# A change to a kernel

A Trainium2 kernel in Tile. Each change is traced through the code before it is run; then its result is given, and at the end why.

## The inputs

From the reference program:

~~~python
D_MODEL = 1024
BATCH = 1
SEQ = 512
DEPTH = 1
DEC_BATCH = 8
DEC_SEQ = 4
PAST_LEN = 2048
PAGE_SIZE = 128
A_HEADS = 8
A_KV = 2
A_REP = A_HEADS // A_KV
A_HD = 64
CMP_BLOCK = 32
CMP_STRIDE = 16
SEL_BLOCK = 64
TOP_N = 16
WINDOW = 512
Q_BLOCK = 128
N_BUCKETS = 32
MAX_DIST = 2048
M_HEADS = 4
M_HD = 128
M_CHUNK = 64
G_HEADS = 4
G_HD = 128
G_CHUNK = 64
CONV_W = 4
W_A = A_HEADS * A_HD
W_M = M_HEADS * M_HD
W_G = G_HEADS * G_HD
N_BRANCH = 3
EPS = 1e-6
NEG = -1e30
IN_SPLITS = (
    ('a_q', W_A),
    ('a_kv', 3 * 2 * A_KV * A_HD),
    ('a_gate', A_HEADS * 3),
    ('a_z', W_A),
    ('m_qkv', 3 * W_M),
    ('m_if', 2 * M_HEADS),
    ('m_o', W_M),
    ('m_z', W_M),
    ('g_qkv', 3 * W_G),
    ('g_ab', 2 * G_HEADS),
    ('g_z', W_G),
    ('merge', N_BRANCH * D_MODEL),
)
N_IN = sum(w for _, w in IN_SPLITS)
kernel_name = 'hybrid_nsa_mlstm_gdn_step'
~~~

The reference program's inputs, by name, type and shape:

~~~text
x_prompt: float32 [1, 512, 1024]
x_sample: float32 [8, 4, 1024]
cache_cmp_kv: float32 [1, 160, 128, 2, 2, 64]
cache_sel_kv: float32 [1, 160, 128, 2, 2, 64]
cache_win_kv: float32 [1, 8, 512, 2, 2, 64]
state_mlstm_C: float32 [1, 8, 4, 128, 128]
state_mlstm_n: float32 [1, 8, 4, 128]
state_mlstm_m: float32 [1, 8, 4]
state_gdn_S: float32 [1, 8, 4, 128, 128]
state_gdn_conv: float32 [1, 8, 3, 1536]
page_table: int32 [8, 16]
norm_g: float32 [1, 1024]
w_in: float32 [1, 1024, 9512]
a_qn: float32 [1, 64]
a_kn: float32 [1, 3, 64]
a_cmp_wk: float32 [1, 2, 32, 64, 64]
a_cmp_wv: float32 [1, 2, 32, 64, 64]
rel_bias: float32 [32, 8]
m_bi: float32 [1, 4]
m_bf: float32 [1, 4]
m_hn: float32 [1, 128]
g_conv: float32 [1, 4, 1536]
g_A_log: float32 [1, 4]
g_dt_bias: float32 [1, 4]
g_hn: float32 [1, 128]
w_branch: float32 [1, 3, 512, 1024]
w_out: float32 [1, 1024, 1024]
~~~

## The kernel

This version passes the check below. Parts that the changes do not touch are left out, as marked.

~~~python
import math
from contextlib import ExitStack, contextmanager
import numpy as np
import concourse.bass as bass
import concourse.tile as tile
from concourse import mybir
from concourse._compat import with_exitstack
F32 = mybir.dt.float32
R32 = mybir.dt.float32r
I32 = mybir.dt.int32
AF = mybir.ActivationFunctionType
ALU = mybir.AluOpType
AX = mybir.AxisListType
PSUM = bass.MemoryType.PSUM
DRAM = bass.MemoryType.DRAM
D = 1024
T = 512
NB = 8
NT = 4
NS = NB * NT
N = T + NS
HF = N // 2
QT = N // 4
# ... lines 24 to 30 left out
A2 = 4096
# ... lines 32 to 36 left out
LOW = 100000
# ... lines 38 to 46 left out
def _col_order():
# ... lines 48 to 55 left out
    cols = list(misc)
# ... lines 57 to 74 left out
def _consts():
# ... lines 76 to 95 left out
    lt = (p % 32)[:, None] < i32[None]
# ... lines 97 to 117 left out
    nm = np.zeros((128, 2, 32))
# ... lines 119 to 135 left out
    for t in range(4):
# ... lines 137 to 142 left out
        bb = _bucket(np.concatenate([dsel, dwin, dnew, dcmp]))
# ... lines 144 to 149 left out
def _layout(i):
# ... lines 151 to 155 left out
    cols = np.array(_col_order())
# ... lines 157 to 215 left out
def tile_step(ctx: ExitStack, tc: tile.TileContext, A, O):
# ... lines 217 to 221 left out
    pj = pool("pj", 2, space=PSUM)
    psa = ExitStack()
    pa, pc = [psa.enter_context(tc.tile_pool(name=n, bufs=b, space=PSUM)) for n, b in (("pa", 4), ("pc", 2))]
    dr = pool("dr", 1, space=DRAM)
    ctr = {}
    def nm(base):
        ctr[base] = ctr.get(base, 0) + 1
        return f"{base}_{ctr[base]}"
    def cpt(name, shape, dt=F32):
        return cp.tile(shape, dt, tag=name, name=name)
    arena = cpt("arena", [128, AC])
    B2, B3 = A1 + 1, A1 + A2 + 2
    tiles = [(B3, arena)]
    holes = [(B3, AC)]
    def lend(o, t, w):
        tiles.append((o, t))
        holes.insert(0, (o, w))
        holes.sort()
# ... lines 240 to 242 left out
    class Reg:
        def __init__(self, cols, end=False):
            if end:
                i = max(i for i, (o, w) in enumerate(holes) if w >= cols)
                o, w = holes[i]
                holes[i] = (o, w - cols)
                self.o, self.w, self.u = o + w - cols, cols, 0
                return
            for i, (o, w) in enumerate(holes):
                if w >= cols:
                    holes[i] = (o + cols, w - cols)
                    self.o, self.w, self.u = o, cols, 0
                    return
            raise ValueError(f"arena: {cols} columns in {holes}")
        def cols(self, a, b):
            o, t = max((x for x in tiles if x[0] <= self.o), key=lambda x: x[0])
            return t[:, self.o - o + a:self.o - o + b]
        def t(self, *shape):
            w = math.prod(shape)
            if self.u + w > self.w:
                raise ValueError(f"region of {self.w} columns: {self.u} + {w}")
            a = self.cols(self.u, self.u + w)
            self.u += w
            if len(shape) == 1:
                return a
            k = "abcd"[:len(shape)]
            return a.rearrange("p (" + " ".join(k) + ") -> p " + " ".join(k), **{c: n for c, n in zip(k, shape)})
        def ring(self, n, *shape):
            ts_ = [self.t(*shape) for _ in range(n)]
            st = [0]
            def nxt():
                st[0] += 1
                return ts_[(st[0] - 1) % n]
            return nxt
        def free(self):
            holes.append((self.o, self.w))
            holes.sort()
            out = []
            for o, w in holes:
                if out and out[-1][0] + out[-1][1] == o:
                    out[-1] = (out[-1][0], out[-1][1] + w)
                else:
                    out.append((o, w))
            holes[:] = [h for h in out if h[1]]
    def pat(shape=(128, 512)):
        return pa.tile(list(shape), F32, tag="pa", name=nm("pa"))
# ... lines 289 to 291 left out
    def C(name, *shape):
        o, w = _CI[name]
        a = cst[:, o:o + w]
        if shape:
            pat_ = "p (" + " ".join("abcd"[:len(shape)]) + ") -> p " + " ".join("abcd"[:len(shape)])
            a = a.rearrange(pat_, **{"abcd"[k]: shape[k] for k in range(len(shape))})
        return a
    ident = C('ident')
    def tr(out, in_):
        k = in_.shape[0]
        nc.tensor.transpose(out, in_, ident[:k, :k])
# ... lines 303 to 306 left out
    X = Reg(8 * N + 2 * N + N)
# ... lines 308 to 311 left out
    id32r = rp.tile([128, 32], R32, tag="id32r", name="id32r")
# ... lines 313 to 335 left out
        nc.scalar.copy(out=wh[:, :k, :], in_=wr[:, :k, :])
# ... lines 337 to 343 left out
            p = pj.tile([128, HF], F32, tag="pj", name=nm("pj"))
# ... lines 345 to 353 left out
        for _ in gemm_steps(wt, mh, ml, k, sink, rot):
# ... lines 355 to 359 left out
    def proj(j, sink):
# ... lines 361 to 371 left out
    pss = pat()
# ... lines 373 to 401 left out
    nc.scalar.copy(out=rb[:, :T], in_=pb)
# ... lines 403 to 406 left out
        nc.scalar.copy(out=xh[:, k, :], in_=xn)
# ... lines 408 to 460 left out
    zd = dr.tile([3, 4, 128, N], F32, tag="zd", name="zd")
# ... lines 462 to 468 left out
    def za_tile(t):
        z = yield from silu2(J_AZ + t)
        nc.gpsimd.dma_start(out=zd[0, t], in_=z)
    def zg_tile(t):
        z = yield from silu2(J_GZ + t)
        nc.gpsimd.dma_start(out=zd[2, t], in_=z)
    def zm_tile(t):
# ... lines 476 to 486 left out
    queue = []
    job = []
# ... lines 489 to 494 left out
    def fill(n):
        while n > 0 and (job or queue):
            while len(job) < AHEAD and queue:
                prime()
            try:
                n -= not next(job[0][1])
            except StopIteration:
                job.pop(0)
    @contextmanager
    def low(n=LOW):
        p = tc.cur_priority
        tc.cur_priority = p + n
        yield
        tc.cur_priority = p
# ... lines 509 to 543 left out
    nc.scalar.copy(out=cl[Lr], in_=gp[32:36, :])
# ... lines 545 to 590 left out
    gs = dr.tile([9, 4, N], F32, tag="gs", name="gs")
# ... lines 592 to 614 left out
    gpk = cpt("gpk", [128, 4, 2, 8])
    pk = pat()
    for c in range(8):
        for h2 in range(2):
            nc.tensor.matmul(pk[h2 * 64:(h2 + 1) * 64, c * 36:(c + 1) * 36], lhsT=gq[:, c * 64:(c + 1) * 64],
                             rhs=ident[:36, :36], start=True, stop=True)
    for h2 in range(2):
        hs = slice(h2 * 64, h2 * 64 + 64)
# ... lines 623 to 628 left out
    KV_ = Reg(12 * N + 2 * QT, True)
    vTt = [KV0.t(N), KV_.t(N), KV_.t(N)]
    rwr, sqr = KV_.ring(7, N), KV_.ring(3, N)
# ... lines 632 to 634 left out
    pss = pc.tile([128, 512], F32, tag="pc", name="pss")
    def sums(ps, lhsT, sq, s, first, last):
        for q in range(s.start // QT, s.stop // QT):
            nc.tensor.matmul(ps[32 * q:32 * q + 32, :QT], lhsT=lhsT, rhs=sq[:, q * QT:q * QT + QT], start=first, stop=last)
# ... lines 639 to 664 left out
    lend(0, tp.tile([128, A1], F32, tag="low", name="low"), A1)
    lps = ExitStack()
    lend(B2, lps.enter_context(tc.tile_pool(name="lp", bufs=1)).tile([128, A2], F32, tag="low2", name="low2"), A2)
    KVR, KVR2 = Reg(1024), Reg(3072)
    NA = Reg(6 * N + 2 * 5 * 128 + 128 + 32 + 128 + 512)
    kTt = [KV0.t(N), NA.t(N), NA.t(N)]
    qT = [NA.t(N) for r in range(4)]
    def rsq(ps, scale, bias, v):
        nc.vector.tensor_scalar(out=v[:, 0], in0=ps[:, :QT], scalar1=scale, scalar2=bias, op0=ALU.mult, op1=ALU.add)
        nc.scalar.activation(out=v[:, 1], in_=v[:, 0], func=AF.Sqrt)
        nc.vector.reciprocal(out=v[:, 0], in_=v[:, 1])
        for q in range(4):
            r, c = slice(32 * q, 32 * q + 32), slice(q * QT, q * QT + QT)
            nc.scalar.copy(out=hl_[r, 0, c], in_=v[r, 0])
            nc.vector.tensor_tensor(out=hl_[r, 1, c], in0=v[r, 0], in1=hl_[r, 0, c].bitcast(F32), op=ALU.subtract)
    def spread(p, lt, h):
        for k in range(2):
            nc.tensor.matmul(p[:, :HF], lhsT=lt, rhs=hl_[:, k, h * HF:h * HF + HF], start=(k == 0), stop=(k == 1))
# ... lines 683 to 687 left out
    for t in range(7):
        dst = kTt[t] if t < 3 else qT[t - 3]
# ... lines 690 to 702 left out
        nc.scalar.copy(out=vtm[b][:, :4, :], in_=p.rearrange("p (a b) -> p a b", b=128))
# ... lines 704 to 736 left out
    for src, d in ((RBt.rearrange("p b r -> p (b r)"), rb2), (V(VREL, 8), vr2)):
        nc.scalar.copy(out=d[:, 0, :], in_=src)
        nc.vector.tensor_tensor(out=d[:, 1, :], in0=src, in1=d[:, 0, :].bitcast(F32), op=ALU.subtract)
    for k in range(2):
        nc.scalar.copy(out=hl_[:32, k, :512], in_=ohp_[:32, k * 512:k * 512 + 512])
# ... lines 742 to 744 left out
        nc.scalar.copy(out=btt[:8, k, 544 - 544 * k:1056 - 544 * k], in_=p[:8, :])
# ... lines 746 to 748 left out
        nc.scalar.copy(out=hl_[:, k, :w], in_=ohs_[:, c:c + w])
# ... lines 750 to 752 left out
        nc.scalar.copy(out=bias[:, c:c + w], in_=p[:, :w])
# ... lines 754 to 769 left out
        for j, (w_, src) in enumerate(zip(wkv, (kTt[0], vTt[0]))):
# ... lines 771 to 780 left out
    nc.scalar.copy(out=kc[:, :31], in_=p[:, :31])
# ... lines 782 to 835 left out
    last_ld = [None, None, None]
    def cmp_set(S):
        acc = pc.tile([128, 512], F32, tag="pc", name=nm("cacc"))
# ... lines 839 to 915 left out
        oc = pc.tile([128, 512], F32, tag="pc", name=nm("oc"))
# ... lines 917 to 970 left out
        last_ld[2] = nc.scalar.copy(out=t, in_=p.rearrange("p (s r) -> p s r", s=4))
# ... lines 972 to 984 left out
        acc = pc.tile([128, 512], F32, tag="pc", name=nm("sacc"))
# ... lines 986 to 1033 left out
        acc = pc.tile([128, 512], F32, tag="pc", name=nm("wacc"))
# ... lines 1035 to 1059 left out
    pa, pc, pg = pool("pa2", 3, space=PSUM), pool("pc2", 1, space=PSUM), pool("pg", 2, space=PSUM)
    def pgt():
        return pg.tile([128, 512], F32, tag="pg", name=nm("pg"))
# ... lines 1063 to 1065 left out
    ks_ = ExitStack()
# ... lines 1067 to 1077 left out
    PC = Reg(2 * (512 + 32))
    PS = Reg(2 * 3 * 512)
    ptc = [None, None]
    for g in range(2):
        tcb, sc_, pc_ = PS.t(512), PS.t(512), PS.t(4, 4, 32)
# ... lines 1083 to 1108 left out
        nc.scalar.copy(out=ptc[g], in_=p)
    PS.free()
    PR = Reg(4 * 512 + 5 * 512 + 7 * 512 + 2 * 512 + 8 * 8)
# ... lines 1112 to 1118 left out
    def att(r, trp):
        acc = pc.tile([128, 512], F32, tag="pc", name=nm("pacc"))
# ... lines 1121 to 1127 left out
        for i in range(4):
# ... lines 1129 to 1131 left out
            for b in (1, 2):
                ps = [pat() for g in range(2)]
# ... lines 1134 to 1162 left out
        nc.scalar.copy(out=ost, in_=acc)
# ... lines 1164 to 1178 left out
    ML_ = Reg(1536 + 512 + 2 * 512 + 4 * 132 + 512 + 2 * 4 * 132 + 512 + 16 * 4, True)
# ... lines 1180 to 1183 left out
    dn, rec, ssq, rst = [ML_.t(16) for _ in range(4)]
# ... lines 1185 to 1191 left out
    for c in range(4):
# ... lines 1193 to 1196 left out
        nc.sync.dma_start(out=mb, in_=bc1(gs[1][:, cs], 128))
        if c:
            qt = qtr()
            nc.sync.dma_start(out=qt, in_=bc1(gs[2][:, cs], 128))
            for h in range(4):
                nc.gpsimd.tensor_tensor(out=qt[:, h, :], in0=qt[:, h, :], in1=mc[:, h, :], op=ALU.mult)
        p = pgt()
        for h in range(4):
            nc.tensor.matmul(p[:, h * 128:h * 128 + 128], lhsT=mc[:, 4 + h, :], rhs=mc[:, h, :], start=True, stop=True)
        for h in range(4):
            nc.vector.scalar_tensor_tensor(out=e[:, h, :], in0=mb[:, h, :], scalar=gtm[:, c, h:1 + h], in1=C('mtri'),
                                           op0=ALU.subtract, op1=ALU.max)
        nc.scalar.activation(out=e, in_=e, func=AF.Exp, scale=-1.0)
        nc.vector.tensor_tensor(out=e, in0=e, in1=p.rearrange("p (h t) -> p h t", h=4), op=ALU.mult)
        p = pgt()
        for h in range(4):
            tr(p[:, h * 128:h * 128 + 128], mc[:, 4 + h, :])
        nc.vector.tensor_tensor(out=kw, in0=p.rearrange("p (h d) -> p h d", h=4),
                                in1=gtm[:, c, 16:20].unsqueeze(2).to_broadcast([128, 4, 128]), op=ALU.mult)
        p = pgt()
        for h in range(4):
            tr(p[:, h * 128:h * 128 + 128], mc[:, 8 + h, :])
        nc.scalar.copy(out=va[:, :, :128], in_=p.rearrange("p (h d) -> p h d", h=4))
        for h0 in (0, 2):
            p = pgt()
            pv_ = p[:, :258].rearrange("p (h e) -> p h e", h=2)
            for h in (h0, h0 + 1):
                nc.tensor.matmul(pv_[:, h - h0, :], lhsT=e[:, h, :], rhs=va[:, h, :129], start=True, stop=(c == 0))
                if c:
                    nc.tensor.matmul(pv_[:, h - h0, :], lhsT=qt[:, h, :], rhs=Cp[:, h, :129], start=False, stop=True)
            i = c * 4 + h0
            nc.scalar.activation(out=dn[:, i:i + 2].unsqueeze(2), in_=pv_[:, :, 128:129], func=AF.Abs)
            nc.vector.tensor_tensor(out=dn[:, i:i + 2], in0=dn[:, i:i + 2], in1=gtm[:, c, 12 + h0:14 + h0], op=ALU.max)
            nc.vector.reciprocal(out=rec[:, i:i + 2], in_=dn[:, i:i + 2])
            nc.vector.tensor_tensor(out=hm[:, h0:h0 + 2, :], in0=pv_[:, :, :128],
                                    in1=rec[:, i:i + 2].unsqueeze(2).to_broadcast([128, 2, 128]), op=ALU.mult)
        Cn = csr()
        for h0 in (0, 2):
            p = pgt()
            pv_ = p[:, :258].rearrange("p (h e) -> p h e", h=2)
            for h in (h0, h0 + 1):
                nc.tensor.matmul(pv_[:, h - h0, :], lhsT=kw[:, h, :], rhs=va[:, h, :129], start=True, stop=True)
            if c == 0:
                nc.scalar.copy(out=Cn[:, h0:h0 + 2, :129], in_=pv_)
            else:
                for h in (h0, h0 + 1):
                    nc.vector.scalar_tensor_tensor(out=Cn[:, h, :129], in0=Cp[:, h, :129], scalar=bcol[:, 0, h, c:c + 1],
                                                   in1=pv_[:, h - h0, :], op0=ALU.mult, op1=ALU.add)
        Cp = Cn
        i4 = slice(c * 4, c * 4 + 4)
        head_norm(hm, 128, 4, ssq[:, i4], rst[:, i4], e)
        p = pgt()
        for h in range(4):
            tr(p[:, h * 128:h * 128 + 128], hm[:, h, :])
        nc.scalar.copy(out=kw, in_=p.rearrange("p (h t) -> p h t", h=4))
        nc.scalar.dma_start(out=od[1, :, :, cs].rearrange("h p n -> p h n"), in_=kw)
    nc.sync.dma_start(out=O['mCp'].rearrange("h d e -> d h e"), in_=Cp[:, :, :128])
    mnp = cpt("mnp", [128, 4])
    nc.gpsimd.tensor_copy(out=mnp.unsqueeze(2), in_=Cp[:, :, 128:129])
    nc.sync.dma_start(out=O['mnp'], in_=mnp)
    ML_.free()
    HB = NB // 2
    MS = Reg(HB * 4 * 132 + 1056 + HB * 129 + 132 + 3 * 128 + 32 * 3 + 64 + 8, True)
# ... lines 1260 to 1264 left out
    for h in range(4):
        nc.sync.dma_start(out=e_s[Hq(h)], in_=gs[1, h:h + 1, T:].to_broadcast([32, 32]))
    nc.vector.tensor_scalar(out=e_s, in0=e_s, scalar1=gS_[:, 0:1], scalar2=None, op0=ALU.subtract)
    nc.vector.tensor_tensor(out=e_s, in0=e_s, in1=C('stri'), op=ALU.max)
    nc.scalar.activation(out=e_s, in_=e_s, func=AF.Exp, scale=-1.0)
# ... lines 1270 to 1273 left out
    p = pgt()
# ... lines 1275 to 1277 left out
    p = pgt()
    for i, m in enumerate((mk_, mv_)):
# ... lines 1280 to 1283 left out
    nc.scalar.copy(out=vas[:, :128], in_=p[:, 128:256])
    po = pgt()
    for b0 in (0, HB):
# ... lines 1287 to 1294 left out
        nc.vector.tensor_tensor(out=vm, in0=vas[:, :129].unsqueeze(1).to_broadcast([128, HB, 129]),
                                in1=C('bsel')[:, b0:b0 + HB].unsqueeze(2).to_broadcast([128, HB, 129]), op=ALU.mult)
        for b in range(0, HB, 2):
            for h in range(4):
                p = pgt()
                nc.tensor.matmul(p[:, :258], lhsT=kws[Hq(h)], rhs=vm[Hq(h), b:b + 2, :].rearrange("p b e -> p (b e)"), start=True, stop=True)
                s4 = Cs[:, b:b + 2, h, :129]
                nc.gpsimd.tensor_tensor(out=s4, in0=s4, in1=bcol[:, 0, h, 4 + b0 + b:6 + b0 + b].unsqueeze(2).to_broadcast([128, 2, 129]), op=ALU.mult)
                nc.vector.tensor_tensor(out=s4, in0=s4, in1=p[:, :258].rearrange("p (b e) -> p b e", b=2), op=ALU.add)
        nc.scalar.dma_start(out=O['mCs'][b0:b0 + HB].rearrange("b h d e -> d (b h) e"),
# ... lines 1305 to 1308 left out
    nc.scalar.activation(out=s8[:, 0:1], in_=po[:, 128:129], func=AF.Abs)
    nc.vector.tensor_tensor(out=s8[:, 0:1], in0=s8[:, 0:1], in1=gS_[:, 3:4], op=ALU.max)
    nc.vector.reciprocal(out=s8[:, 1:2], in_=s8[:, 0:1])
    nc.vector.tensor_scalar(out=h_s, in0=po[:, :128], scalar1=s8[:, 1:2], scalar2=None, op0=ALU.mult)
    head_norm(h_s.unsqueeze(1), 128, 1, s8[:, 2:3], s8[:, 3:4], sq_s.unsqueeze(1))
    p = pgt()
    tr(p[:, :128], h_s)
    nc.scalar.copy(out=h_s, in_=p[:, :128])
    nc.scalar.dma_start(out=od[1, :, :, T:].rearrange("h p n -> p h n"), in_=h_s.rearrange("p (h t) -> p h t", h=4))
    nc.sync.dma_start(out=O['mns'], in_=n1)
    MS.free()
    MLq.free()
# ... lines 1321 to 1326 stand in the diff
    thr, zr, tpr = TP.ring(1, N), TP.ring(2, N), TP.ring(1, N)
    KQ = gqt[:, :4096].rearrange("p (a c q h i) -> p a c q h i", a=2, c=8, q=2, h=2)
    KQh = lambda h, q: KQ[:, h // 2, :, q, h % 2, :]
    KQs = gqt[:, 4096:].rearrange("p (h i) -> p h i", h=4)
    gvT = GV.t(4, N)
    gvf = gvT.rearrange("p h n -> p (h n)")
    gvp = gvf[:, :2048].rearrange("p (a c h i) -> p a c h i", a=2, c=8, h=2)
    gvs = gvf[:, 2048:].rearrange("p (h n) -> p h n", h=4)
    rawr, cvr = CV.ring(2, 572), CV.ring(3, 572)
    gst, gco, gcs_ = CV.t(12, NB, 3), CV.t(12, 3), CV.t(12, NB, 3)
    nc.scalar.dma_start(out=gst, in_=A['gcv'])
    cvw = V(VCONV, 48).rearrange("p (t j) -> p t j", j=4)
    def g_tile(t):
# ... lines 1340 to 1344 left out
        def sink(s, p):
            if s.start == 0:
                nc.scalar.copy(out=rw[:, 3:3 + HF], in_=p)
            else:
                nc.scalar.copy(out=rw[:, 3 + HF:515], in_=p[:, :T - HF])
                nc.vector.tensor_copy(out=rs[:, :, 3:7], in_=p[:, T - HF:].rearrange("p (b x) -> p b x", x=4))
        yield from proj_steps(J_G + t, sink)
        nc.gpsimd.tensor_copy(out=gco[:, t], in_=rw[:, 512:515])
        nc.gpsimd.tensor_copy(out=gcs_[:, t], in_=rs[:, :, 4:7])
        cv = cvr()
        nc.scalar.activation(out=cv[:, :568], in_=rw[:, :568], func=AF.Copy, scale=cvw[:, t, 0:1])
        for j in range(1, 4):
            nc.vector.scalar_tensor_tensor(out=cv[:, :568], in0=rw[:, j:j + 568], scalar=cvw[:, t, j:j + 1], in1=cv[:, :568],
                                           op0=ALU.mult, op1=ALU.add)
        th = cvr()
        nc.scalar.activation(out=th[:, :568], in_=cv[:, :568], func=AF.Tanh, scale=0.5)
        h = t % 4
        if t < 8:
            o = 64 * (t < 4)
            dp, dsm = KQh(h, int(t < 4)), KQs[:, h, o // 2:o // 2 + 32]
        else:
            dp, dsm = gvp[:, h // 2, :, h % 2, :], gvs[:, h]
        sm_ = lambda x: x[:, 515:571].rearrange("p (b x) -> p b x", x=7)[:, :, :4]
        nc.vector.scalar_tensor_tensor(out=dp, in0=th[:, :T].rearrange("p (c i) -> p c i", i=64), scalar=1.0,
# ... lines 1369 to 1412 stand in the diff
    SG = Reg(4096 + 1024 + 9 * 128 + 64 * 2 + 16)
    Sg = SG.t(NB, 4, 128)
    kM = [KM.t(4 * 256 + 32) for _ in range(2)]
    vm = SG.t(NB, 128)
    v_s, k_s, r_s, br, xs, o_s, sq_s, D_s, A_s = [SG.t(128) for _ in range(9)]
    ng_s, sc8 = SG.t(32), SG.t(8)
    for b in range(0, NB, 2):
        nc.sync.dma_start(out=Sg[:, b:b + 2].rearrange("p b h e -> p (b h) e"),
                          in_=A['gS'][b:b + 2].rearrange("b h d e -> d (b h) e"))
    for h in range(4):
        nc.sync.dma_start(out=ng_s[32 * h:32 * h + 32, :], in_=gs[5, h:h + 1, T:].to_broadcast([32, 32]))
    for q in range(2):
        nc.gpsimd.memset(kM[q], 0.0)
        for h in range(4):
            nc.gpsimd.tensor_copy(out=kM[q][:, h * 256:h * 256 + 288].rearrange("p (b x) -> p b x", x=36)[:, :, :4],
                                  in_=KQs[:, h, q * 32:q * 32 + 32].rearrange("p (b t) -> p b t", t=4))
    Dt, aTs, At = D_s[:, :32], D_s[:, 32:64], A_s[:, :32]
    nc.vector.tensor_scalar(out=Dt, in0=ng_s, scalar1=gS_[:, 5:6], scalar2=None, op0=ALU.subtract)
    nc.vector.tensor_tensor(out=Dt, in0=Dt, in1=C('stri'), op=ALU.max)
    nc.scalar.activation(out=Dt, in_=Dt, func=AF.Exp, scale=-1.0)
    p = pgt()
    for h in range(4):
        nc.tensor.matmul(p[Hq(h), :64], lhsT=KQs[:, h, 0:32], rhs=KQs[:, h, :], start=True, stop=True)
    nc.vector.tensor_tensor(out=At, in0=p[:, :32], in1=Dt, op=ALU.mult)
    nc.vector.tensor_tensor(out=At, in0=At, in1=C('sstrict'), op=ALU.mult)
    nc.vector.tensor_tensor(out=aTs, in0=p[:, 32:64], in1=Dt, op=ALU.mult)
    p = pgt()
    for h in range(4):
        nc.tensor.matmul(p[Hq(h), :128], lhsT=gvs[:, h], rhs=ident, start=True, stop=True)
    for h in range(4):
        nc.tensor.matmul(p[Hq(h), 128:256], lhsT=KQs[:, h, 0:32], rhs=ident, start=True, stop=True)
    nc.scalar.mul(out=v_s, in_=p[:, :128], mul=0.5)
    nc.vector.tensor_scalar(out=k_s, in0=p[:, 128:256], scalar1=gS_[:, 7:8], scalar2=None, op0=ALU.mult)
    p = pgt()
# ... lines 1447 to 1459 left out
    for it in range(3):
        p = pgt()
# ... lines 1462 to 1465 left out
    p = pgt()
# ... lines 1467 to 1470 left out
    p = pgt()
    tr(p[:, :128], o_s)
    nc.vector.tensor_copy(out=ogs, in_=p[:, :128].rearrange("p (h t) -> p h t", h=4))
    nc.vector.tensor_tensor(out=vm, in0=xs.unsqueeze(1).to_broadcast([128, NB, 128]),
                            in1=C('bsel').unsqueeze(2).to_broadcast([128, NB, 128]), op=ALU.mult)
    for b4 in range(0, NB, 4):
        for h in range(4):
            p = pgt()
            nc.tensor.matmul(p, lhsT=k_s[Hq(h)], rhs=vm[Hq(h), b4:b4 + 4, :].rearrange("p b e -> p (b e)"), start=True, stop=True)
            s4 = Sg[:, b4:b4 + 4, h, :]
            nc.gpsimd.tensor_tensor(out=s4, in0=s4, in1=bcol[:, 1, h, 8 + b4:12 + b4].unsqueeze(2).to_broadcast([128, 4, 128]), op=ALU.mult)
            nc.vector.tensor_tensor(out=s4, in0=s4, in1=p.rearrange("p (b e) -> p b e", b=4), op=ALU.add)
        nc.sync.dma_start(out=O['gSs'][b4:b4 + 4].rearrange("b h d e -> d (b h) e"),
                          in_=Sg[:, b4:b4 + 4].rearrange("p b h e -> p (b h) e"))
    SG.free()
    KM.free()
# ... lines 1487 to 1507 stand in the diff
        z = gzr()
# ... lines 1509 to 1628 stand in the diff
        Sn = Sr()
        for hp in range(2):
            for h2 in range(2):
                nc.tensor.matmul(pS[h2][:, hp * 128:hp * 128 + 128], lhsT=kpk[H2(h2), hp, c, :], rhs=vn[H2(h2), hp, :], start=True, stop=True)
        for hp in range(2):
            for h2 in range(2):
                h = hp * 2 + h2
                if c == 0:
                    nc.vector.tensor_copy(out=Sn[:, h, :], in_=pS[h2][:, hp * 128:hp * 128 + 128])
                else:
# ... lines 1639 to 1653 stand in the diff
                i4 = slice((c // 4 * 2 + hp) * 4, (c // 4 * 2 + hp) * 4 + 4)
                head_norm(o_[:, hp, c4:c + 1, :], 128, 4, ssq[:, i4], rst[:, i4], vpk[:, hp, c4:c + 1, :])
                p = pat()
                for k in range(4):
                    tr(p[:, k * 128:k * 128 + 128], o_[:, hp, c4 + k, :])
                for h2 in range(2):
                    z = gvT[:, hp * 2 + h2, c4 * 64:c4 * 64 + 256]
                    nc.vector.scalar_tensor_tensor(
# ... lines 1662 to 1667 stand in the diff
    TP.u = 0
    tmr, mzr, mor = TM.ring(3, N), TP.ring(2, N), TP.ring(2, N)
    oh_, ol_ = [None], [None]
    def put(c, s, src, e=nc.gpsimd):
        nc.scalar.copy(out=oh_[0][:, c, s], in_=src)
        e.tensor_tensor(out=ol_[0][:, c, s], in0=src, in1=oh_[0][:, c, s].bitcast(F32), op=ALU.subtract)
    def merge(i, first):
        for j in range(8):
            tm = tmr()
            nc.sync.dma_start(out=tm, in_=mgd[i * 8 + j])
            def sink(s, p):
# ... lines 1679 to 1685 left out
    MPR.free()
    for i, sc_ in ((0, 0.5), (1, hns[:, 1:2])):
        oh_[0], ol_[0] = xh[:, 4 * i:4 * i + 4, :], xl[:, 4 * i:4 * i + 4, :]
        for t in range(4):
            if i == 0:
                z = gaT[t]
            else:
                z, o = mzr(), mor()
                nc.sync.dma_start(out=z, in_=zd[i, t])
                nc.sync.dma_start(out=o, in_=od[i, t])
                nc.vector.scalar_tensor_tensor(out=z, in0=z, scalar=sc_, in1=o, op0=ALU.mult, op1=ALU.mult)
            put(t, slice(0, N), z, nc.vector if t % 2 == i else nc.gpsimd)
        merge(i, i == 0)
        if i == 0:
            for s in (slice(0, 256), slice(256, 512), slice(512, N)):
                for t in range(4):
                    put(t, s, gvT[:, t, s])
    oh_[0], ol_[0] = xh[:, 0:4, :], xl[:, 0:4, :]
    merge(2, False)
    XR = Reg(3 * N)
    xrr = XR.ring(3, N)
    for j in range(8):
        k = (j + 4) % 8
        nc.scalar.mul(out=xh[:, k, :], in_=yacc[:, j, :], mul=0.5)
        nc.vector.scalar_tensor_tensor(out=xl[:, k, :], in0=yacc[:, j, :], scalar=0.5, in1=xh[:, k, :].bitcast(F32),
                                       op0=ALU.mult, op1=ALU.subtract)
    for j in range(8):
        xr = xrr()
        nc.sync.dma_start(out=xr, in_=A['xT'][:, j, :])
        def sink(s, p):
            nc.vector.tensor_tensor(out=xr[:, s], in0=xr[:, s], in1=p, op=ALU.add)
            if j == 7:
                nc.sync.dma_start(out=O['yT'][j][:, s], in_=xr[:, s])
# ... lines 1719 to 1721 left out
        else:
            ps = [pj.tile([128, HF], F32, tag="pj", name=nm("pj")) for h in range(2)]
            ops = [(w[i > 1], (xh, xl, xh)[i], c) for c in range(8) for i in range(3)]
            for i, (wt, m, c) in enumerate(ops):
                for h in range(2):
                    nc.tensor.matmul(ps[h], lhsT=wt[:, c, :], rhs=m[:, (c + 4) % 8, h * HF:h * HF + HF], start=(i == 0), stop=(i == 23))
            for h in range(2):
                sink(slice(h * HF, h * HF + HF), ps[h])
        if j < 7:
            nc.sync.dma_start(out=O['yT'][j], in_=xr)
def _kernel(inputs):
# ... lines 1733 to 1736 left out
    A, O, arrays = {}, {}, {}
    for n, a in arr.items():
        arrays[f"in_{n}_dram"] = a
        A[n] = nc.dram_tensor(f"in_{n}_dram", a.shape, mybir.dt.from_np(a.dtype), kind="ExternalInput").ap()
    for n, s in _OUTS:
        O[n] = nc.dram_tensor(f"out_{n}_dram", s, F32, kind="ExternalOutput").ap()
    with tile.TileContext(nc, schedule_with_timeline_sim=True) as tc:
        tile_step(tc, A, O)
    r = _run(nc, [arrays], core_ids=[0]).results[0]
    return _collect({n: r[f"out_{n}_dram"] for n, _ in _OUTS})
def _collect(r):
# ... lines 1748 to 1757 left out
    out += [r['gcp'].transpose(2, 1, 0).reshape(1, 1, 3, 1536), r['gcs'].transpose(2, 3, 1, 0).reshape(1, NB, 3, 1536)]
# ... lines 1759 to 1761 left out
~~~

## The check

Each version is built for the chip and then run in the instruction-level simulator with its race detector on. The run must end, and the outputs must be finite and agree with the reference within bounds. A version can fail by a data race, a semaphore race, a deadlock, NaN or inf, wrong values, a read of memory that it has not written, or a refusal by the build. The simulator fills memory that was never written with NaN and refuses most reads of bytes that still belong to an earlier tile. Tile gives a tile its slot at its first write; tiles of one tag take their slots in the order in which the code first writes them, while other ready work may be reordered; a deadlock over slots is found when the kernel is built.

## Change 1, to the kernel above

~~~diff
--- before.py
+++ after.py
@@ -1321,6 +1321,20 @@
     for r in range(ATTN, 4):
         att(r, pgt)
     nc.gpsimd.memset(hl_.bitcast(F32), 0.0)
+    ks_.close()
+    PR.free()
+    PC.free()
+    NA.free()
+    lend(B2, pool("lp2", 1).tile([128, A2], F32, tag="low3", name="low3"), A2)
+    W1 = Reg(2048)
+    ZB = Reg(4 * 256)
+    W2, W3 = Reg(2 * 1024), Reg(4 * 1024)
+    Dm = W1.t(2, 8, 64)
+    Bp, aT = [W2.t(2, 8, 64) for _ in range(2)]
+    T3, T4, T5, bb = [W3.t(2, 8, 64) for _ in range(4)]
+    Zb, Zy, Zp, Yc = [ZB.t(16, 16) for _ in range(4)]
+    flat = lambda a: a.rearrange("p h c i -> p (h c) i")
+    H2 = lambda h2: slice(h2 * 64, h2 * 64 + 64)
     CV = Reg(2 * 572 + 3 * 572 + 288 + 36 + 288)
     GV = Reg(4 * N, True)
     TP = Reg(4 * N, True)
@@ -1369,44 +1383,147 @@
                                        in1=cv[:, :T].rearrange("p (c i) -> p c i", i=64), op0=ALU.add, op1=ALU.mult)
         nc.vector.scalar_tensor_tensor(out=dsm.rearrange("p (b x) -> p b x", x=4), in0=sm_(th), scalar=1.0, in1=sm_(cv),
                                        op0=ALU.add, op1=ALU.mult)
-    queue[:0] = [('g-proj', g_tile, t) for t in range(12)]
-    with tc.issue_after(last_ld[2].ins):
+    def g_tiles(ts):
+        queue[:0] = [('g-proj', g_tile, t) for t in ts]
         while any(q[0] == 'g-proj' for q in queue + job):
             fill(1)
-    nc.sync.dma_start(out=O['gcp'], in_=gco)
-    nc.sync.dma_start(out=O['gcs'], in_=gcs_)
-    CV.free()
     LG = Reg(2 * N + 2 * QT)
-    sqr = LG.ring(2, N)
-    pss = pj.tile([128, HF], F32, tag="pj", name=nm("pj"))
-    for t in range(8):
-        h, o, sq = t % 4, 64 * (t < 4), sqr()
-        s4 = sq.rearrange("p (q x) -> p q x", q=4)
-        nc.scalar.activation(out=s4[:, :, :128].rearrange("p q (c i) -> p q c i", c=2),
-                             in_=KQh(h, o // 64).rearrange("p (q c) i -> p q c i", q=4), func=AF.Square)
-        nc.scalar.activation(out=s4[:, :, 128:], in_=KQs[:, h, o // 2:o // 2 + 32].rearrange("p (q x) -> p q x", q=4), func=AF.Square)
-        sums(pss, C('gsum')[:, 8 - t:40 - t], sq, slice(0, N), t == 0, t == 7)
-    rsq(pss, C('gsc'), C('gbi'), LG.t(2, QT))
-    for t in range(8):
-        h, o = t % 4, 64 * (t < 4)
-        lt = id32r[:, t:t + 1].to_broadcast([128, 128])
-        for q in (0, 2):
-            p = pat()
-            spread(p, lt, q // 2)
-            p = p[:, :2 * QT].rearrange("p (q x) -> p q x", q=2)
-            dp = KQh(h, o // 64)[:, 2 * q:2 * q + 4].rearrange("p (q c) i -> p q c i", q=2)
-            nc.vector.tensor_tensor(out=dp, in0=dp, in1=p[:, :, :128].rearrange("p q (c i) -> p q c i", c=2), op=ALU.mult)
-            dsm = KQs[:, h, o // 2 + 8 * q:o // 2 + 8 * q + 16].rearrange("p (q x) -> p q x", q=2)
-            nc.vector.tensor_tensor(out=dsm, in0=dsm, in1=p[:, :, 128:], op=ALU.mult)
-    LG.free()
-    ks_.close()
-    PR.free()
-    PC.free()
-    NA.free()
-    lend(B2, pool("lp2", 1).tile([128, A2], F32, tag="low3", name="low3"), A2)
+    sqr, lgg = LG.ring(2, N), LG.t(2, QT)
+    def g_norm(ts):
+        pss = pj.tile([128, HF], F32, tag="pj", name=nm("pj"))
+        for t in ts:
+            h, o, sq = t % 4, 64 * (t < 4), sqr()
+            s4 = sq.rearrange("p (q x) -> p q x", q=4)
+            nc.scalar.activation(out=s4[:, :, :128].rearrange("p q (c i) -> p q c i", c=2),
+                                 in_=KQh(h, o // 64).rearrange("p (q c) i -> p q c i", q=4), func=AF.Square)
+            nc.scalar.activation(out=s4[:, :, 128:], in_=KQs[:, h, o // 2:o // 2 + 32].rearrange("p (q x) -> p q x", q=4), func=AF.Square)
+            sums(pss, C('gsum')[:, 8 - t:40 - t], sq, slice(0, N), t == ts[0], t == ts[-1])
+        rsq(pss, C('gsc'), C('gbi'), lgg)
+        for t in ts:
+            h, o = t % 4, 64 * (t < 4)
+            lt = id32r[:, t:t + 1].to_broadcast([128, 128])
+            for q in (0, 2):
+                p = pat()
+                spread(p, lt, q // 2)
+                p = p[:, :2 * QT].rearrange("p (q x) -> p q x", q=2)
+                dp = KQh(h, o // 64)[:, 2 * q:2 * q + 4].rearrange("p (q c) i -> p q c i", q=2)
+                nc.vector.tensor_tensor(out=dp, in0=dp, in1=p[:, :, :128].rearrange("p q (c i) -> p q c i", c=2), op=ALU.mult)
+                dsm = KQs[:, h, o // 2 + 8 * q:o // 2 + 8 * q + 16].rearrange("p (q x) -> p q x", q=2)
+                nc.vector.tensor_tensor(out=dsm, in0=dsm, in1=p[:, :, 128:], op=ALU.mult)
     hns = cpt("hns", [128, 2])
     nc.vector.tensor_scalar(out=hns[:, 0:1], in0=V(VGHN), scalar1=0.5, scalar2=None, op0=ALU.mult)
     nc.vector.tensor_scalar(out=hns[:, 1:2], in0=V(VMHN), scalar1=0.25, scalar2=None, op0=ALU.mult)
+    with tc.issue_after(last_ld[2].ins):
+        g_tiles(range(4, 8))
+    g_norm(range(4, 8))
+    for h2 in range(2):
+        hs = slice(h2 * 64, h2 * 64 + 64)
+        for dst, q in ((Dm, 5), (bb, 8)):
+            src = gs[q].rearrange("(o a b) t -> o a b t", o=1, b=2)[:, :, h2, :T]
+            nc.sync.dma_start(out=dst[hs].rearrange("p h c i -> p h (c i)"), in_=src.to_broadcast([64, 2, T]))
+    gb = lambda q: gpk[:, q].rearrange("p h c -> p (h c)").unsqueeze(2)
+    nc.vector.tensor_tensor(out=flat(Dm), in0=flat(Dm), in1=gb(0).to_broadcast([128, 16, 64]), op=ALU.subtract)
+    nc.vector.tensor_tensor(out=flat(Dm), in0=flat(Dm), in1=C('gtri').unsqueeze(1).to_broadcast([128, 16, 64]), op=ALU.max)
+    nc.scalar.activation(out=Dm, in_=Dm, func=AF.Exp, scale=-1.0)
+    Db = T3
+    nc.vector.tensor_tensor(out=flat(Db), in0=flat(Dm), in1=gb(3).to_broadcast([128, 16, 64]), op=ALU.mult)
+    def k_by(q, ev):
+        for hp in range(2):
+            p = pat()
+            pv_ = p.rearrange("p (c i) -> p c i", c=8)
+            for c in range(8):
+                for h2 in range(2):
+                    nc.tensor.matmul(pv_[H2(h2), c, :], lhsT=KQ[:, hp, c, 0, h2, :], rhs=KQ[:, hp, c, q, h2, :], start=True, stop=True)
+            ev(hp, pv_)
+    k_by(0, lambda hp, p: nc.vector.tensor_tensor(out=Bp[:, hp], in0=p, in1=Db[:, hp], op=ALU.mult))
+    bd = dr.tile([128, 16, 64], F32, tag="bd", name="bd")
+    bd2 = dr.tile([128, 16, 16], F32, tag="bd2", name="bd2")
+    nc.sync.dma_start(out=bd, in_=flat(Bp))
+    for k in range(8):
+        nc.sync.dma_start(out=Zb[k * 16:k * 16 + 16],
+                          in_=bd[k * 16:k * 16 + 16, :, (k % 4) * 16:(k % 4) * 16 + 16].rearrange("j k i -> k j i"))
+    zf = lambda a: a.rearrange("p a b -> p (a b)")
+    nc.vector.tensor_scalar(out=zf(Zb), in0=zf(Zb), scalar1=-1.0, scalar2=None, op0=ALU.mult)
+    nc.gpsimd.memset(zf(Zy), 0.0)
+    for z_ in (Zb, Zy):
+        nc.vector.memset(zf(z_)[:, 0:256:17], 1.0)
+    for j in range(14, -1, -1):
+        m = 16 - j
+        pr_ = zf(Zp)[:, :m * m].rearrange("p (i k) -> p i k", k=m)
+        nc.vector.tensor_tensor(out=pr_, in0=Zb[:, j, j:].unsqueeze(1).to_broadcast([128, m, m]),
+                                in1=Zy[:, j:, j:].rearrange("p k i -> p i k"), op=ALU.mult)
+        nc.vector.tensor_reduce(out=Zy[:, j, j:], in_=pr_, axis=AX.X, op=ALU.add)
+    for k in range(8):
+        nc.sync.dma_start(out=bd2[k * 16:k * 16 + 16].rearrange("j k i -> k j i"), in_=Zy[k * 16:k * 16 + 16])
+    nc.sync.dma_start(out=Yc, in_=bd2)
+    Y = T3
+    nc.vector.tensor_tensor(out=flat(Y).rearrange("p k (q i) -> p k q i", q=4),
+                            in0=Yc.unsqueeze(2).to_broadcast([128, 16, 4, 16]),
+                            in1=C('blk16').rearrange("p (o q u) -> p o q u", o=1, u=1).to_broadcast([128, 16, 4, 16]), op=ALU.mult)
+    def diag(lhs, rhs, ev):
+        for hp in range(2):
+            p = pat()
+            pv_ = p.rearrange("p (c i) -> p c i", c=8)
+            for c in range(8):
+                for h2 in range(2):
+                    nc.tensor.matmul(pv_[H2(h2), c, :], lhsT=lhs[H2(h2), hp, c, :],
+                                     rhs=rhs[H2(h2)] if len(rhs.shape) == 2 else rhs[H2(h2), hp, c, :],
+                                     start=True, stop=True)
+            ev(hp, pv_)
+    YT, (P1, Bm) = W1.t(2, 8, 64), (T4, T5)
+    diag(Y, C('id64'), lambda hp, p: nc.scalar.copy(out=YT[:, hp], in_=p))
+    for lev, msk in enumerate(('off16', 'off32')):
+        nc.gpsimd.tensor_tensor(out=flat(Bm), in0=flat(Bp), in1=C(msk).unsqueeze(1).to_broadcast([128, 16, 64]), op=ALU.mult)
+        diag(Bm, YT, lambda hp, p: nc.scalar.copy(out=P1[:, hp], in_=p))
+        if lev == 0:
+            diag(Y, P1, lambda hp, p: nc.vector.tensor_tensor(out=YT[:, hp], in0=YT[:, hp], in1=p, op=ALU.add))
+        diag(P1, Y, lambda hp, p: nc.vector.tensor_tensor(out=Y[:, hp], in0=Y[:, hp], in1=p, op=ALU.add))
+    nc.vector.tensor_tensor(out=flat(Y), in0=flat(Y), in1=flat(bb), op=ALU.mult)
+    g_tiles((0, 1, 2, 3, 8, 9, 10, 11))
+    nc.sync.dma_start(out=O['gcp'], in_=gco)
+    nc.sync.dma_start(out=O['gcs'], in_=gcs_)
+    g_norm(range(4))
+    LG.free()
+    CV.free()
+    k_by(1, lambda hp, p: nc.vector.tensor_tensor(out=aT[:, hp], in0=p, in1=Dm[:, hp], op=ALU.mult))
+    ZB.free()
+    VP = Reg(2048 * 2 + 1024 + 512 + 64)
+    vpk, kpk = VP.t(2, 8, 128), VP.t(2, 8, 128)
+    Sr, vnr = VP.ring(2, 4, 128), VP.ring(2, 2, 128)
+    neG, rst, ssq = VP.t(2, 8), VP.t(16), VP.t(16)
+    EG = Reg(1024)
+    eg = EG.t(2, 8, 64)
+    for hp in range(2):
+        nc.sync.dma_start(out=eg.rearrange("p h c i -> p h (c i)"),
+                          in_=gs[6, 2 * hp:2 * hp + 2, :T].rearrange("(o h) t -> o h t", o=1).to_broadcast([128, 2, T]))
+        for h2 in range(2):
+            nc.gpsimd.tensor_tensor(out=KQ[:, hp, :, 1, h2, :], in0=KQ[:, hp, :, 1, h2, :], in1=eg[:, h2], op=ALU.mult)
+    EG.free()
+    nc.vector.tensor_scalar(out=neG, in0=gpk[:, 1], scalar1=-1.0, scalar2=None, op0=ALU.mult)
+    kne = W3.cols(1024, 3 * 1024).rearrange("p (h c e) -> p h c e", h=2, c=8)
+    for src in (None, KQ):
+        for hp in range(2):
+            for c4 in range(0, 8, 4):
+                p = pat()
+                pv_ = p.rearrange("p (c x) -> p c x", c=4)
+                for c in range(4):
+                    lt = gvp[:, hp, c4 + c] if src is None else KQ[:, hp, c4 + c, 0]
+                    tr(pv_[:, c, :], lt.rearrange("p h i -> p (h i)"))
+                if src is None:
+                    nc.scalar.mul(out=vpk[:, hp, c4:c4 + 4, :], in_=pv_, mul=0.5)
+                else:
+                    for dst, sc_ in ((kne, neG[:, hp, c4:c4 + 4]), (kpk, gpk[:, 2, hp, c4:c4 + 4])):
+                        nc.vector.tensor_tensor(out=dst[:, hp, c4:c4 + 4, :], in0=pv_,
+                                                in1=sc_.unsqueeze(2).to_broadcast([128, 4, 128]), op=ALU.mult)
+    nW = [a.rearrange("p (c h i) -> p c h i", c=8, h=2) for a in (W2.cols(0, 1024), W1.cols(1024, 2048))]
+    for hp in range(2):
+        ps = [pgt() for _ in range(2)]
+        for c in range(8):
+            for h2 in range(2):
+                nc.tensor.matmul(ps[h2][:, c * 64:c * 64 + 64], lhsT=kne[H2(h2), hp, c, :], rhs=Y[H2(h2), hp, c, :], start=True, stop=True)
+        for h2 in range(2):
+            nc.scalar.copy(out=nW[hp][:, :, h2, :], in_=ps[h2].rearrange("p (c i) -> p c i", c=8))
+    nc.sync.dma_start(out=gvT, in_=zd[2].rearrange("t p n -> p t n"))
     OG = Reg(4 * NS)
     ogs = OG.t(4, NS)
     KM = Reg(2 * (1024 + 32))
@@ -1487,21 +1604,10 @@
     queue += [('z-a', za_tile, t) for t in range(4)] + [('z-g', zg_tile, t) for t in range(4)]
     queue += [('z-m', zm_tile, t) for t in range(4)]
     with low():
-        fill(6 * len(queue) + 24 + 6 * len(job))
+        fill(9999)
     YA = Reg(8 * N, True)
     yacc = YA.t(8, N)
     TM = Reg(3 * N, True)
-    W1 = Reg(1024)
-    ZB = Reg(4 * 256)
-    W2, W3 = Reg(2 * 1024), Reg(4 * 1024)
-    Dm = W1.t(2, 8, 64)
-    Bp, aT = [W2.t(2, 8, 64) for _ in range(2)]
-    T3, T4, T5, bb = [W3.t(2, 8, 64) for _ in range(4)]
-    VP = Reg(2048 * 2 + 1024 + 1024 + 64)
-    vpk, kpk = VP.t(2, 8, 128), VP.t(2, 8, 128)
-    Sr = VP.ring(2, 4, 128)
-    rr, vnr = VP.ring(2, 2, 128), VP.ring(2, 2, 128)
-    neG, rst = VP.t(2, 8), VP.t(16)
     GA, GZ = Reg(4 * N), Reg(N)
     gaT, gzr = [GA.t(N) for _ in range(4)], GZ.ring(1, N)
     for t in range(4):
@@ -1509,120 +1615,28 @@
         nc.sync.dma_start(out=z, in_=zd[0, t])
         nc.sync.dma_start(out=gaT[t], in_=od[0, t])
         nc.vector.scalar_tensor_tensor(out=gaT[t], in0=gaT[t], scalar=0.5, in1=z, op0=ALU.mult, op1=ALU.mult)
-    Zb, Zy, Zp, Yc = [ZB.t(16, 16) for _ in range(4)]
-    flat = lambda a: a.rearrange("p h c i -> p (h c) i")
-    for h2 in range(2):
-        hs = slice(h2 * 64, h2 * 64 + 64)
-        for dst, q in ((Dm, 5), (bb, 8)):
-            src = gs[q].rearrange("(o a b) t -> o a b t", o=1, b=2)[:, :, h2, :T]
-            nc.sync.dma_start(out=dst[hs].rearrange("p h c i -> p h (c i)"), in_=src.to_broadcast([64, 2, T]))
-    gb = lambda q: gpk[:, q].rearrange("p h c -> p (h c)").unsqueeze(2)
-    nc.vector.tensor_tensor(out=flat(Dm), in0=flat(Dm), in1=gb(0).to_broadcast([128, 16, 64]), op=ALU.subtract)
-    nc.vector.tensor_tensor(out=flat(Dm), in0=flat(Dm), in1=C('gtri').unsqueeze(1).to_broadcast([128, 16, 64]), op=ALU.max)
-    nc.scalar.activation(out=Dm, in_=Dm, func=AF.Exp, scale=-1.0)
-    Db = T3
-    nc.vector.tensor_tensor(out=flat(Db), in0=flat(Dm), in1=gb(3).to_broadcast([128, 16, 64]), op=ALU.mult)
-    nc.vector.tensor_scalar(out=neG, in0=gpk[:, 1], scalar1=-1.0, scalar2=None, op0=ALU.mult)
-    H2 = lambda h2: slice(h2 * 64, h2 * 64 + 64)
-    for hp in range(2):
-        for c4 in range(0, 8, 4):
-            p = pat()
-            pv_ = p.rearrange("p (c x) -> p c x", c=4)
-            for c in range(4):
-                for h2 in range(2):
-                    h = hp * 2 + h2
-                    nc.tensor.matmul(pv_[H2(h2), c, :].rearrange("p (q i) -> p q i", q=2), lhsT=KQ[:, hp, c4 + c, 0, h2, :],
-                                     rhs=KQ[:, hp, c4 + c, :, h2, :], start=True, stop=True)
-            nc.vector.tensor_tensor(out=Bp[:, hp, c4:c4 + 4, :], in0=pv_[:, :, :64], in1=Db[:, hp, c4:c4 + 4, :], op=ALU.mult)
-            nc.vector.tensor_tensor(out=aT[:, hp, c4:c4 + 4, :], in0=pv_[:, :, 64:], in1=Dm[:, hp, c4:c4 + 4, :], op=ALU.mult)
-    for src, dst, sc_ in ((None, vpk, 0), (KQ, kpk, 1)):
-        for hp in range(2):
-            for c4 in range(0, 8, 4):
-                p = pat()
-                pv_ = p.rearrange("p (c x) -> p c x", c=4)
-                for c in range(4):
-                    lt = gvp[:, hp, c4 + c] if src is None else KQ[:, hp, c4 + c, 0]
-                    tr(pv_[:, c, :], lt.rearrange("p h i -> p (h i)"))
-                if src is None:
-                    nc.scalar.mul(out=dst[:, hp, c4:c4 + 4, :], in_=pv_, mul=0.5)
-                else:
-                    nc.vector.tensor_tensor(out=dst[:, hp, c4:c4 + 4, :], in0=pv_,
-                                            in1=gpk[:, 2, hp, c4:c4 + 4].unsqueeze(2).to_broadcast([128, 4, 128]), op=ALU.mult)
-    nc.sync.dma_start(out=gvT, in_=zd[2].rearrange("t p n -> p t n"))
     nc.vector.scalar_tensor_tensor(out=gvT[:, :, T:], in0=gvT[:, :, T:], scalar=hns[:, 0:1], in1=ogs, op0=ALU.mult, op1=ALU.mult)
-    bd = dr.tile([128, 16, 64], F32, tag="bd", name="bd")
-    bd2 = dr.tile([128, 16, 16], F32, tag="bd2", name="bd2")
-    nc.sync.dma_start(out=bd, in_=flat(Bp))
-    for k in range(8):
-        nc.sync.dma_start(out=Zb[k * 16:k * 16 + 16],
-                          in_=bd[k * 16:k * 16 + 16, :, (k % 4) * 16:(k % 4) * 16 + 16].rearrange("j k i -> k j i"))
-    zf = lambda a: a.rearrange("p a b -> p (a b)")
-    nc.vector.tensor_scalar(out=zf(Zb), in0=zf(Zb), scalar1=-1.0, scalar2=None, op0=ALU.mult)
-    nc.gpsimd.memset(zf(Zy), 0.0)
-    for z_ in (Zb, Zy):
-        nc.vector.memset(zf(z_)[:, 0:256:17], 1.0)
-    for j in range(14, -1, -1):
-        m = 16 - j
-        pr_ = zf(Zp)[:, :m * m].rearrange("p (i k) -> p i k", k=m)
-        nc.vector.tensor_tensor(out=pr_, in0=Zb[:, j, j:].unsqueeze(1).to_broadcast([128, m, m]),
-                                in1=Zy[:, j:, j:].rearrange("p k i -> p i k"), op=ALU.mult)
-        nc.vector.tensor_reduce(out=Zy[:, j, j:], in_=pr_, axis=AX.X, op=ALU.add)
-    for k in range(8):
-        nc.sync.dma_start(out=bd2[k * 16:k * 16 + 16].rearrange("j k i -> k j i"), in_=Zy[k * 16:k * 16 + 16])
-    nc.sync.dma_start(out=Yc, in_=bd2)
-    Y = T3
-    nc.vector.tensor_tensor(out=flat(Y).rearrange("p k (q i) -> p k q i", q=4),
-                            in0=Yc.unsqueeze(2).to_broadcast([128, 16, 4, 16]),
-                            in1=C('blk16').rearrange("p (o q u) -> p o q u", o=1, u=1).to_broadcast([128, 16, 4, 16]), op=ALU.mult)
-    def diag(lhs, rhs, ev):
-        for hp in range(2):
-            p = pat()
-            pv_ = p.rearrange("p (c i) -> p c i", c=8)
-            for c in range(8):
-                for h2 in range(2):
-                    nc.tensor.matmul(pv_[H2(h2), c, :], lhsT=lhs[H2(h2), hp, c, :],
-                                     rhs=rhs[H2(h2)] if len(rhs.shape) == 2 else rhs[H2(h2), hp, c, :],
-                                     start=True, stop=True)
-            ev(hp, pv_)
-    YT = Dm
-    P1, Bm = T4, T5
-    diag(Y, C('id64'), lambda hp, p: nc.scalar.copy(out=YT[:, hp], in_=p))
-    for lev, msk in enumerate(('off16', 'off32')):
-        nc.gpsimd.tensor_tensor(out=flat(Bm), in0=flat(Bp), in1=C(msk).unsqueeze(1).to_broadcast([128, 16, 64]), op=ALU.mult)
-        diag(Bm, YT, lambda hp, p: nc.scalar.copy(out=P1[:, hp], in_=p))
-        if lev == 0:
-            diag(Y, P1, lambda hp, p: nc.vector.tensor_tensor(out=YT[:, hp], in0=YT[:, hp], in1=p, op=ALU.add))
-        diag(P1, Y, lambda hp, p: nc.vector.tensor_tensor(out=Y[:, hp], in0=Y[:, hp], in1=p, op=ALU.add))
-    nc.vector.tensor_tensor(out=flat(Y), in0=flat(Y), in1=flat(bb), op=ALU.mult)
-    with low():
-        fill(9999)
-    ZB.free()
-    W1.free()
-    o_ = W3.cols(1024, 3 * 1024).rearrange("p (h c e) -> p h c e", h=2, c=8)
+    o_ = kne
     S_ = None
-    ssq = VP.t(16)
-    for c in range(8):
-        r = rr()
-        if c == 0:
-            rsrc = [vpk[:, hp, 0, :] for hp in range(2)]
-        else:
-            pA = pat()
-            pv_ = pA.rearrange("p (q h e) -> p q h e", q=2, h=2)
-            for q in range(2):
-                for hp in range(2):
-                    for h2 in range(2):
-                        nc.tensor.matmul(pv_[H2(h2), q, hp, :], lhsT=KQ[:, hp, c, q, h2, :],
-                                         rhs=S_[:, hp * 2 + h2, :], start=True, stop=True)
-            for hp in range(2):
-                nc.vector.scalar_tensor_tensor(out=r[:, hp, :], in0=pv_[:, 0, hp, :], scalar=neG[:, hp, c:c + 1],
-                                               in1=vpk[:, hp, c, :], op0=ALU.mult, op1=ALU.add)
-            for hp in range(2):
-                nc.vector.tensor_scalar(out=o_[:, hp, c, :], in0=pv_[:, 1, hp, :], scalar1=gpk[:, 1, hp, c:c + 1], scalar2=None, op0=ALU.mult)
-            rsrc = [r[:, hp, :] for hp in range(2)]
-        pB = pat()
+    def solved(c):
+        p = pat()
         for hp in range(2):
             for h2 in range(2):
-                nc.tensor.matmul(pB[H2(h2), hp * 128:hp * 128 + 128], lhsT=Y[H2(h2), hp, c, :], rhs=rsrc[hp][H2(h2)], start=True, stop=True)
+                nc.tensor.matmul(p[H2(h2), hp * 128:hp * 128 + 128], lhsT=Y[H2(h2), hp, c, :], rhs=vpk[H2(h2), hp, c, :],
+                                 start=True, stop=(c == 0))
+        return p
+    pB = solved(0)
+    for c in range(8):
+        pO = pc.tile([128, 512], F32, tag="pc", name=nm("pO"))
+        if c:
+            for hp in range(2):
+                for h2 in range(2):
+                    nc.tensor.matmul(pB[H2(h2), hp * 128:hp * 128 + 128], lhsT=nW[hp][:, c, h2, :], rhs=S_[:, hp * 2 + h2, :],
+                                     start=False, stop=True)
+            for hp in range(2):
+                for h2 in range(2):
+                    nc.tensor.matmul(pO[H2(h2), hp * 128:hp * 128 + 128], lhsT=KQ[:, hp, c, 1, h2, :], rhs=S_[:, hp * 2 + h2, :],
+                                     start=True, stop=False)
         vn = vnr()
         nc.scalar.copy(out=vn, in_=pB[:, :256].rearrange("p (h e) -> p h e", h=2))
         pS = [pgt() for _ in range(2)]
@@ -1639,15 +1653,13 @@
                     nc.vector.scalar_tensor_tensor(out=Sn[:, h, :], in0=S_[:, h, :], scalar=bcol[:, 1, h, c:c + 1],
                                                    in1=pS[h2][:, hp * 128:hp * 128 + 128], op0=ALU.mult, op1=ALU.add)
         S_ = Sn
-        pO = pat()
         for hp in range(2):
             for h2 in range(2):
-                nc.tensor.matmul(pO[H2(h2), hp * 128:hp * 128 + 128], lhsT=aT[H2(h2), hp, c, :], rhs=vn[H2(h2), hp, :], start=True, stop=True)
-        pv_ = pO[:, :256].rearrange("p (h e) -> p h e", h=2)
-        if c == 0:
-            nc.scalar.copy(out=o_[:, :, c, :], in_=pv_)
-        else:
-            nc.vector.tensor_tensor(out=o_[:, :, c, :], in0=o_[:, :, c, :], in1=pv_, op=ALU.add)
+                nc.tensor.matmul(pO[H2(h2), hp * 128:hp * 128 + 128], lhsT=aT[H2(h2), hp, c, :], rhs=vn[H2(h2), hp, :],
+                                 start=(c == 0), stop=True)
+        if c < 7:
+            pB = solved(c + 1)
+        nc.scalar.copy(out=o_[:, :, c, :], in_=pO[:, :256].rearrange("p (h e) -> p h e", h=2))
         if c % 4 == 3:
             c4 = c - 3
             for hp in range(2):
@@ -1662,6 +1674,7 @@
                         out=z.rearrange("p (c i) -> p c i", c=4), in0=z.rearrange("p (c i) -> p c i", c=4), scalar=hns[:, 0:1],
                         in1=p.rearrange("p (c h i) -> p c h i", c=4, h=2)[:, :, h2, :], op0=ALU.mult, op1=ALU.mult)
     nc.sync.dma_start(out=O['gSp'].rearrange("h d e -> d h e"), in_=S_)
+    W1.free()
     VP.free()
     W2.free()
     W3.free()
~~~

### Trace

1. The diff, hunk by hunk.
 - After `memset(hl_...)`: closes `ks_`, frees `PR`, `PC`, `NA`, lends `low3`, and takes `W1` (now 2048 columns), `ZB`, `W2`, `W3` with their sub-tiles.
 - The g projections become `g_tiles(4..7)`, then later `(0..3, 8..11)`. Normalisation becomes `g_norm`, called twice.
 - The Gram products, 16×16 inversion, `Y`, `YT` (own columns of `W1`), `vpk`, `kpk`, `kne`, `nW` and the scaling of q by `gs[6]` move ahead of the decode block (`SG`).
 - `nc.sync.dma_start(out=gvT, in_=zd[2]...)` moves ahead of `OG`, `KM`, `SG`.
 - After `KM.free()`: one `fill(9999)` replaces the counted fill, and the old block is deleted.
 - The chunk loop: `solved(c)` opens `pB`, `pO` comes from pool `pc`, and both are continued with `start=False`.
 - `W1.free()` moves to the end.

2. Region columns. `Dm` takes `W1` 0..1023, `YT` 1024..2047. `W2` holds `Bp` 0..1023 and `aT` 1024..2047. `W3` holds `T3`, `T4`, `T5`, `bb`, 1024 each. `kne = W3.cols(1024, 3072)` covers `T4` and `T5`, which are dead after the second `diag` level. `nW[0]` covers `Bp`, last read by the `Bm` product, and `nW[1]` covers `YT`, last read by the `diag` calls before it. `aT`, `Y` and `Dm` are not touched by these. `VP` holds 4096 + 1024 + 512 + 48 of 5696 columns. These fit.

3. `g_norm(range(4, 8))`: does a partial `ts` leave rows unwritten? `sums` uses `C('gsum')[:, 8 - t:40 - t]`, 32 columns, so every trip writes all 32 rows of each quadrant; for t=4 it starts and for t=7 it stops. The four q write four different quadrants, so their starts do not clear each other. `rsq` then fills all rows. `spread` selects row t with `id32r`. Rows whose sum is zero get the bias `gbi`, as rows past 7 already did. Closed.

4. Is k complete before the first Gram product? `o = 64 * (t < 4)` and `KQh(h, int(t < 4))`: tiles 4..7 write q index 0, which `k_by(0, ...)` reads on both operands. `k_by(1, ...)`, after tiles 0..3 are projected and normalised, reads index 1, before the `eg` scaling. That ordering holds. Whether `gs[6]` equals `gpk[:, 1]` row for row is decided in omitted lines.

5. `pc` has one slot here. `pO` of trip c is released after the `nc.scalar.copy(out=o_...)` of trip c, and `pO` of trip c+1 is first written later in code order. `pat` has three slots and at most `pB` plus one or two others are alive. No slot cycle appears.

6. The moved DMA `nc.sync.dma_start(out=gvT, in_=zd[2].rearrange(...))`: who writes `zd[2]` before it? The only printed writer is `zg_tile`: `nc.gpsimd.dma_start(out=zd[2, t], in_=z)`. It runs only as a queue entry, and the printed line that enters it is `queue += [('z-a', za_tile, t) ...] + [('z-g', zg_tile, t) ...]`, the context line after `KM.free()`.

7. Order in the code before the change: `SG` block, `KM.free()`, `queue +=`, `fill(6 * len(queue) + ...)`, then the Gram block, then the DMA from `zd[2]`. With 12 entries that fill runs before the read. Order after: `nW` loop, DMA from `zd[2]`, `OG`, `KM`, `SG` block, `KM.free()`, `queue +=`, `fill(9999)`. The entries t=0..3 do not exist in the queue when the read is recorded, so no `fill` before it could issue them. Tile derives dependencies from the access history in code order, so the later writes can only be placed behind this read, not in front of it.

8. Does any other writer put data under that name? `za_tile` writes `zd[0, t]`, and it and `zm_tile` are queued on the same late lines. So no printed write to any part of `zd` precedes the read. The tile is a DRAM tile of pool `dr`; the read of 4×128×N elements meets bytes that nobody wrote. The finding holds on every schedule.

9. A second effect of the same line: `gvs = gvf[:, 2048:]` is a view of `gvT`. The decode block still has `nc.tensor.matmul(p[Hq(h), :128], lhsT=gvs[:, h], rhs=ident, ...)`, now after the DMA replaced all of `gvT`. The decode v values are lost there; unwritten bytes would enter `v_s`.

10. The chunk loop, PSUM bits. `solved(c)` issues hp=0/h2=0, hp=0/h2=1, hp=1/h2=0, hp=1/h2=1, all `start=True`, in one bank. The Trainium skill's PSUM page states that a first matmul clears the written bits over the whole 2 KiB bank on the quadrants it writes. For h2=0, partitions 0..63, the hp=1 start at columns 128..255 therefore clears the bits of columns 0..127. For c=1 the following `nW[0]` product with `start=False` finds them clear and overwrites, dropping Y·v for hp=0; c=7 does the same. For c=0 there is no continuation. `pO` for c≥1 has the same pattern: the `aT` product on hp=0 replaces q·S. On the chip this gives wrong finite values in heads 0 and 1.

11. Contrast in the mLSTM loop: each h issues its `start=True` and its `start=False` next to each other before the next h starts, so no open group is cleared there. The finding of step 10 stands.

12. Ranking. The read of `zd[2]` ahead of its only writer is met first in program order and is certain on every schedule; the overwritten `gvs` follows from it, and the lost partial sums come later and on the chip would give wrong values. The forecast is a failure by a read of memory that was never written.

Verdict before the run: it reads memory that it has not written, or goes out of bounds (chance of passing: 2 in 100).

### Result

The version produced NaN or inf.

~~~text
NonfiniteError: zd_271 has 278528 nan elements, 100%
~~~

## Why change 1 failed

Another version passed the same check. Against the failing version (the hunks that bear on the fault; 3 others are left out):

~~~diff
--- before.py
+++ after.py
@@ -1485,6 +1485,10 @@
     g_norm(range(4))
     LG.free()
     CV.free()
+    queue += [('z-a', za_tile, t) for t in range(4)] + [('z-g', zg_tile, t) for t in range(4)]
+    queue += [('z-m', zm_tile, t) for t in range(4)]
+    with low():
+        fill(9999)
     k_by(1, lambda hp, p: nc.vector.tensor_tensor(out=aT[:, hp], in0=p, in1=Dm[:, hp], op=ALU.mult))
     ZB.free()
     VP = Reg(2048 * 2 + 1024 + 512 + 64)
@@ -1523,7 +1527,6 @@
                 nc.tensor.matmul(ps[h2][:, c * 64:c * 64 + 64], lhsT=kne[H2(h2), hp, c, :], rhs=Y[H2(h2), hp, c, :], start=True, stop=True)
         for h2 in range(2):
             nc.scalar.copy(out=nW[hp][:, :, h2, :], in_=ps[h2].rearrange("p (c i) -> p c i", c=8))
-    nc.sync.dma_start(out=gvT, in_=zd[2].rearrange("t p n -> p t n"))
     OG = Reg(4 * NS)
     ogs = OG.t(4, NS)
     KM = Reg(2 * (1024 + 32))
@@ -1601,10 +1604,6 @@
                           in_=Sg[:, b4:b4 + 4].rearrange("p b h e -> p (b h) e"))
     SG.free()
     KM.free()
-    queue += [('z-a', za_tile, t) for t in range(4)] + [('z-g', zg_tile, t) for t in range(4)]
-    queue += [('z-m', zm_tile, t) for t in range(4)]
-    with low():
-        fill(9999)
     YA = Reg(8 * N, True)
     yacc = YA.t(8, N)
     TM = Reg(3 * N, True)
@@ -1615,6 +1614,7 @@
         nc.sync.dma_start(out=z, in_=zd[0, t])
         nc.sync.dma_start(out=gaT[t], in_=od[0, t])
         nc.vector.scalar_tensor_tensor(out=gaT[t], in0=gaT[t], scalar=0.5, in1=z, op0=ALU.mult, op1=ALU.mult)
+    nc.sync.dma_start(out=gvT, in_=zd[2].rearrange("t p n -> p t n"))
     nc.vector.scalar_tensor_tensor(out=gvT[:, :, T:], in0=gvT[:, :, T:], scalar=hns[:, 0:1], in1=ogs, op0=ALU.mult, op1=ALU.mult)
     o_ = kne
     S_ = None
~~~

The message names `zd_271` with 278528 NaN elements, 100%. With `N = T + NS` = 512 + 32 = 544, one slice `zd[2]` holds 4·128·544 = 278528 elements, a third of the tile. That is exactly the source of `nc.sync.dma_start(out=gvT, in_=zd[2].rearrange("t p n -> p t n"))`.

The change moved this read ahead of the `SG` block. The printed writer, `nc.gpsimd.dma_start(out=zd[2, t], in_=z)` in `zg_tile`, runs only from the queue. Its entries are added and filled after `KM.free()`. The simulator's NaN fill was therefore still there. The unchanged kernel queued the tiles and ran a counted `fill` before this read.

The rule comes from the check's statement about unwritten memory and from code order: a read recorded before its writer cannot wait for it.

The repair puts the `queue +=` lines and `fill(9999)` before `k_by(1, ...)`, and the DMA after the `gaT` loop. That is a cure. On a chip `gvT`, which gates the output, would take whatever the DRAM held, so results would be wrong there too (not run).

The trace in hindsight. The forecast named the right fault, though the check reported it as NaN or inf and not as a read of unwritten memory. Steps 6 to 8 decided it: reader, sole printed writer, late queue entries. Step 1 is loose where it says that `kne`, `nW` and the scaling of q by `gs[6]` move ahead: the diff shows them as new code, and nothing in the finding rests on that. The message settles the left-out lines behind step 6: nothing earlier filled `zd[2]`. Step 7 says only that the old counted `fill` ran before the read; that it reached the z-g tiles depends on left-out yield counts, and the old kernel's pass supports it. Step 3 rested on the unprinted `gsum` layout, and step 4 left the `gs[6]` rows open; the other version's pass answers both only for the simulator, and only if the three hunks left out do not touch those lines. The faults of steps 9 and 10 were not reached in this run. The passing version does not have the fault of step 9: the DMA now follows the `gvs` reads. The printed hunks do not show what became of the `start` flags of step 10, and three hunks are left out.

To carry over. When a change moves a read of a DRAM scratch tile earlier, find where its writer is actually issued, including work deferred through a queue, and check that the issue still precedes the read.
